# A change to a kernel

A Trainium2 kernel in raw Bass. Each change is traced through the code before it is run; then its result is given, and at the end why.

## The inputs

From the reference program:

~~~python
D_MODEL = 2048
BATCH = 1
SEQ = 256
DEPTH = 2
HEAD_DIM = 128
A_WIDTH = D_MODEL // 2
A_GROUPS = A_WIDTH // 128
CHUNK = 128
B_HEADS = (D_MODEL // 2) // HEAD_DIM
B_WIDTH = B_HEADS * HEAD_DIM
DILATED_PAIRS = ((128, 1), (512, 4), (2048, 16))
ATT_BLOCK = 128
C_HEADS = D_MODEL // HEAD_DIM
C_WIDTH = C_HEADS * HEAD_DIM
D_FF = 4 * D_MODEL
N_EVEN = (DEPTH + 1) // 2
N_ODD = DEPTH // 2
RMS_EPS = 1e-6
LN_EPS = 1e-5
kernel_name = "hybrid_gmlp_dilated_stickbreak_trunk"
_drawn_inputs = setup_inputs
def setup_inputs(seed: int = 0) -> dict:
    key = jax.random.key(seed)
    ks = jax.random.split(key, 16)
    f32 = jnp.float32
    def nrm(k, shape, scale):
        return jax.random.normal(k, shape, f32) * scale
    def gain(k, shape):
        return 1.0 + 0.02 * jax.random.normal(k, shape, f32)
    return {
        "x": jax.random.normal(ks[0], (BATCH, SEQ, D_MODEL), f32),
        "norm_pre_mix": gain(ks[1], (DEPTH, D_MODEL)),
        "norm_post_mix": gain(ks[2], (DEPTH, D_MODEL)),
        "norm_pre_ffn": gain(ks[3], (DEPTH, D_MODEL)),
        "norm_post_ffn": gain(ks[4], (DEPTH, D_MODEL)),
        "ab_w_in": nrm(ks[5], (N_EVEN, D_MODEL, 2 * A_WIDTH + 3 * B_WIDTH), D_MODEL ** -0.5),
        "sgu_ln_g": gain(ks[6], (N_EVEN, A_WIDTH)),
        "sgu_ln_b": nrm(ks[7], (N_EVEN, A_WIDTH), 0.02),
        "sgu_w": nrm(ks[8], (N_EVEN, A_GROUPS, CHUNK, CHUNK), CHUNK ** -0.5),
        "sgu_b": 1.0 + nrm(ks[9], (N_EVEN, A_GROUPS, CHUNK), 0.1),
        "ab_w_out": nrm(ks[10], (N_EVEN, A_WIDTH + B_WIDTH, D_MODEL), (A_WIDTH + B_WIDTH) ** -0.5),
        "sb_w_in": nrm(ks[11], (N_ODD, D_MODEL, 3 * C_WIDTH), D_MODEL ** -0.5),
        "sb_w_out": nrm(ks[12], (N_ODD, C_WIDTH, D_MODEL), C_WIDTH ** -0.5),
        "ffn_w1": nrm(ks[13], (DEPTH, D_MODEL, D_FF), D_MODEL ** -0.5),
        "ffn_w2": nrm(ks[14], (DEPTH, D_FF, D_MODEL), D_FF ** -0.5),
    }
def setup_inputs(seed=0):
    import zlib
    import numpy as np
    out = dict(_drawn_inputs(seed))
    spreads = {}
    factors = {'norm_post_mix': 2.941,
     'norm_pre_ffn': 3.245,
     'norm_post_ffn': 10.363,
     'sgu_ln_g': 6.931,
     'sgu_ln_b': 7.124}
    for name, (base, spread) in spreads.items():
        noise = np.random.default_rng([zlib.crc32(name.encode()), seed]).standard_normal(out[name].shape)
        drawn = base * np.exp(spread * noise) if base else spread * noise
        out[name] = __import__('jax').numpy.asarray(drawn.astype(out[name].dtype))
    for name, factor in factors.items():
        out[name] = (out[name] * factor).astype(out[name].dtype)
    return out
~~~

## The kernel

This version passes the check below. Parts that the changes do not touch are left out, as marked.

~~~python
from contextlib import ExitStack
import numpy as np
import concourse.bass as bass
from concourse import mybir
F32 = mybir.dt.float32
F32R = mybir.dt.float32r
ALU = mybir.AluOpType
ACT = mybir.ActivationFunctionType
AX = mybir.AxisListType
P = 128
T = 256
TB = T // P
D = 2048
KT = D // P
NC = 512
# ... lines 16 to 21 left out
DFF = 4 * D
FGROUPS = DFF // D
HG = 4
# ... lines 25 to 29 left out
TRI = 3 * P
FAR = 1e30
ROW_HALVES = [(b, slice(h * D // 2, (h + 1) * D // 2)) for b in range(TB) for h in range(2)]
# ... lines 33 to 49 left out
    suffix = np.where(p >= j, -1.0, 0.0)
    return np.concatenate([np.eye(P), suffix, -np.ones((P, P)), far, count, mask], axis=1).astype(np.float32)
def trunk_kernel(nc, x_in, pre_mix, post_mix, pre_ffn, post_ffn, ab_w_in, ln_g, ln_b, sgu_w, sgu_b,
                 ab_w_out, sb_w_in, sb_w_out, ffn_w1, ffn_w2, shapes, out):
    ctx = ExitStack()
    with ctx:
        def sb(name, shape, dt=F32):
            return ctx.enter_context(nc.sbuf_tensor(name, shape, dt))
        def sem(name):
# ... lines 59 to 66 stand in the diff
        w_hi = sb("w_hi", [P, RING, 2, NC], F32R)
        w_lo = sb("w_lo", [P, RING, 2, NC], F32R)
        gpost = sb("gpost", [P, D])
        cst = sb("cst", [P, 3 * TRI + 3 * P])
        gpre = sb("gpre", [P, 4 * KT])
        qT = sb("qT", [P, HG, T])
        kT = sb("kT", [P, HG, T])
        v_sb = sb("v_sb", [P, TB, NC])
        soft_hi = sb("soft_hi", [P, 2, TRI], F32R)
        soft_lo = sb("soft_lo", [P, 2, TRI], F32R)
        sum_mats = sb("sum_mats", [P, 2 * P], F32R)
        zs = sb("zs", [P, HG, TRI])
        tmp = sb("tmp", [P, HG, TRI])
        ssy = sb("ssy", [P, TB, 4])
        ssx = sb("ssx", [P, TB, 2])
        rst = sb("rst", [P, 10])
        neg_half = sb("neg_half", [P, 2])
        warm = sb("warm", [P, 2])
        rs_bc = sb("rs_bc", [P, T])
        bn = sb("bn", [P, TB, 2, 6])
        bna = sb("bna", [P, TB, 2])
        mx = sb("mx", [P, 2, HG])
        den = sb("den", [P, 2, HG])
        rden = sb("rden", [P, 2, HG])
# ... lines 91 to 103 stand in the diff
        rs_tiles = rs_bc[:, :].unsqueeze(1).broadcast_to([P, HG, T])
        gated = [junk[:, i * 512:(i + 1) * 512].rearrange("p (g t) -> p g t", t=T) for i in (1, 2)]
        lng_b, lnb_b = gpost[:, 0:A_W], gpost[:, A_W:D]
        def bank2(b):
            return ps[:, 2 * b:2 * b + 2, :]
        def bank2_tiles(b):
            return bank2(b).rearrange("p b (f t) -> p (b f) t", t=T)
        s_x = [sem(f"s_x{i}") for i in range(3)]
        s_id = sem("s_id")
# ... lines 113 to 127 left out
        post_done = sem("post_done")
# ... lines 129 to 133 left out
        s_pow = sem("s_pow")
# ... lines 135 to 138 left out
        s_yg = sem("s_yg")
        s_ysum = sem("s_ysum")
        s_yl = sem("s_yl")
        s_xupd = sem("s_xupd")
        s_dve = sem("s_dve")
        s_rep = sem("s_rep")
        s_rt = sem("s_rt")
        s_tr = sem("s_tr")
# ... lines 147 to 153 stand in the diff
        s_zs = sem("s_zs")
        s_sm = sem("s_sm")
        s_ex = sem("s_ex")
        s_pn = sem("s_pn")
        s_pT = sem("s_pT")
        s_pc = sem("s_pc")
        s_ab = sem("s_ab")
        s_sp = sem("s_sp")
# ... lines 162 to 172 left out
        def _(sp):
            def load_quarter(u, q, w, k0, col):
                if not (isinstance(u, int) and u == 0):
                    sp.wait_ge(lo_ready, 8 * u + (2 * q - 6))
                src = w[bass.ds(k0 + 4 * P * q, 4 * P), bass.ds(col, NC)].rearrange("(k p) n -> p k n", p=P)
# ... lines 178 to 181 left out
            def load_out(u0, w):
                at = 0
                for u, s in OUT_ORDER:
                    if s % 2 == 0:
                        sp.wait_ge(lo_ready, 8 * u0 + 2 * at - 6)
                        src = w[4 * P * (s // 2):4 * P * (s // 2 + 1), u * NC:(u + 1) * NC]
# ... lines 188 to 190 left out
            def load_gain(gain, layer, free_after):
                sp.wait_ge(post_done, free_after)
# ... lines 193 to 250 left out
        def _(pool):
            nc.gpsimd.memset(rs_bc[:, :], 0.0).then_inc(s_warm, 1)
# ... lines 253 to 255 left out
            def power(cols):
# ... lines 257 to 259 left out
                nc.gpsimd.tensor_tensor(rst[:, cols], rst[:, cols], neg_half[:, 0:cols.stop - cols.start], ALU.pow
                                        ).then_inc(s_pow, 1)
# ... lines 262 to 267 left out
            for layer in range(LAYERS):
                for cols in (rs_y0, rs_y1, rs_x):
                    power(cols)
                pool.wait_ge(s_xupd, 2 * X_PARTS * (2 * layer + 1))
                nc.gpsimd.memset(y_sb[:, :, :], 0.0).then_inc(s_y0, 1)
# ... lines 273 to 275 left out
        def _(act):
# ... lines 277 to 291 left out
            def unit(u, post, extras=None, first=1):
                for t in range(first, TICKS):
                    for f in (extras or {}).get(t, []):
                        f()
                    conv_at(u, t)
                post()
                if not (isinstance(u, int) and u == UNITS - 1):
                    conv(u + 1, 4)
            def unit_finished(u):
                act.wait_ge(pe_ticks, 8 * u + 8)
            def nothing():
                pass
            def evacuate(k, j):
                act.wait_ge(s_tr, 8 * k + j + 1)
                b = 2 + j if j < 6 else j - 4
                for i in range(2):
                    kt = 2 * j + i
                    last = nc.scalar.activation(act_hi[:, kt, :], ps[:, b, i * T:(i + 1) * T], ACT.Copy,
                                                scale=gpre[:, k * KT + kt:k * KT + kt + 1])
                last.then_inc(s_ehi, 1)
# ... lines 312 to 356 left out
            def l0_copy_pT(n):
                act.wait_ge(s_pT, n + 1)
                b = 2 * (n % 2)
                nc.scalar.activation(tmp[:, b:b + 2, :], ps[:, 6:8, 0:TRI], ACT.Copy).then_inc(s_pc, 1)
            def o_hi(n, b, tile):
                act.wait_ge(s_o, n + 1)
                nc.scalar.activation(hid_hi[:, bass.ds(tile, 2), :],
                                     ps[:, 6 + b, :].rearrange("p (h t) -> p h t", t=T), ACT.Copy).then_inc(s_ohi, 1)
# ... lines 365 to 380 left out
            def l1_soft_hi(b, grp):
                act.wait_ge(s_sp, 2 * grp + (b + 1))
                nc.scalar.activation(soft_hi[:, :, :], tmp[:, 2:4, :], ACT.Copy).then_inc(s_sphi, 1)
# ... lines 384 to 392 left out
            def qkv_group(u, extras):
                for i in range(3):
                    unit(u + i, nothing, {t - 8 * i: f for t, f in extras.items() if 8 * i < t < 8 * i + 8})
            def sum_squares_psum(u0, c):
                for b in range(TB):
                    if b:
                        act.wait_ge(s_yg, 6 * (u0 == U_OUT1) + 2 * c + 1)
                    square_y(ps[:, 2 * OUT_BUF[c] + b, :], c, b)
            def out_phase(u0, extras, k):
                for t in range(1, 28):
                    for f in extras.get(t, []):
                        f()
                    if t in OUT_POST:
                        act.wait_ge(pe_ticks, 8 * u0 + t)
                        sum_squares_psum(u0, OUT_POST[t])
                    conv_at(u0 + t // 8, t % 8)
                def ready(b):
                    if b == 0:
                        act.wait_ge(s_block0, k)
                    else:
                        act.wait_ge(pe_ticks, 8 * u0 + 32)
# ... lines 414 to 438 stand in the diff
                def ready(b, j=3):
                    act.wait_ge(s_ysum, 8 * layer + 2 * j + b + 1)
                for j in range(3):
                    def post(j=j):
# ... lines 443 to 449 stand in the diff
            def load_gain_rows(i, g, l, signal):
                act.dma_start(tmp[i * KT:(i + 1) * KT, HG - 1, 0:P], g[l].rearrange("(k p) -> k p", p=P)
                              ).then_inc(signal, 16)
            load_gain_rows(0, pre_mix, 0, s_row0)
            act.dma_start(ident, shapes[:, 0:P]).then_inc(s_id, 16)
            act.dma_start(cst[:, P:3 * P], shapes[:, P:3 * P]).then_inc(s_ones, 16)
            act.wait_ge(s_half, 1)
            nc.scalar.activation(warm[:, :], neg_half[:, :], ACT.Gelu)
# ... lines 458 to 461 left out
            nc.scalar.activation(gpre[:, 0:KT], ps[:, 0, 0:KT], ACT.Copy).then_inc(s_prep, 1)
            act.wait_ge(s_prep, 1)
            fill(0, 0)
            def gelu_v(j):
                unit_finished(j)
                act.wait_ge(s_pow, 1)
                for b in range(TB):
                    last = nc.scalar.activation(va_n[:, b, j * NC:(j + 1) * NC], ps[:, 2 * j + b, :], ACT.Gelu,
                                                scale=rst[:, 6 + b:7 + b])
                last.then_inc(act_post, 1)
            def gelu_u(j):
                act.wait_ge(post_done, 3 + j)
                nc.scalar.activation(uT[:, 4 * j:4 * j + 4, :], (qT, kT)[j][:, :, :], ACT.Gelu).then_inc(act_post, 1)
            def gate_hi(m):
                act.wait_ge(s_gate, m + 1)
                nc.scalar.activation(hid_hi[:, 2 * m:2 * m + 2, :],
                                     gated[m % 2], ACT.Copy).then_inc(s_ghi, 1)
            def small_parts():
                act.wait_ge(s_prepT, 2)
                nc.scalar.activation(gpre[:, KT:4 * KT], ps[:, 5, KT:4 * KT], ACT.Copy).then_inc(s_prep, 1)
                act.wait_ge(s_prepT, 4)
                act.wait_ge(s_ssx, 4)
                nc.scalar.activation(sgu_wT, ps[:, 6:8, :].rearrange("p b (g i) -> p (b g) i", i=P), ACT.Copy
# ... lines 485 to 493 left out
            def suffix_matrices():
                nc.scalar.activation(sum_mats[:, :], cst[:, P:3 * P], ACT.Copy).then_inc(s_sums, 1)
# ... lines 496 to 501 left out
        def _(dve):
            steps, powers = [0], [0]
            def chain(ins):
                steps[0] += 1
                ins.then_inc(s_dve, 1)
                dve.wait_ge(s_dve, steps[0])
            def conv(u, t):
                dve.wait_ge(hi_ready, 8 * u + (t + 1))
                h = 2 * (t % 2)
                nc.vector.tensor_tensor(w_lo[:, t % RING, :, :], w_raw[:, t // 2, h:h + 2, :],
                                        w_hi[:, t % RING, :, :].bitcast(F32), ALU.subtract).then_inc(lo_ready, 1)
# ... lines 513 to 517 left out
            def unit(u, post, extras=None, first=1):
                for t in range(first, TICKS):
                    for f in (extras or {}).get(t, []):
                        f()
                    conv_at(u, t)
                post()
                if not (isinstance(u, int) and u == UNITS - 1):
                    conv(u + 1, 4)
            def unit_finished(u):
                dve.wait_ge(pe_ticks, 8 * u + 8)
            def rsqrt(dst, src, scale, eps):
                nc.vector.tensor_scalar(dst, src, scale, eps, ALU.mult, ALU.add).then_inc(s_mean, 1)
                powers[0] += 1
                dve.wait_ge(s_pow, powers[0])
# ... lines 532 to 535 left out
            def update_x(k, b, power, parts):
                dve.wait_ge(s_pow, power)
                dve.wait_ge(s_yl, 2 * k - 1 + b)
                for i in parts:
                    cols = slice(i * D // X_PARTS, (i + 1) * D // X_PARTS)
                    nc.vector.scalar_tensor_tensor(x_sb[:, b, cols], y_sb[:, b, cols], rst[:, 2 + b:3 + b],
                                                   x_sb[:, b, cols], ALU.mult, ALU.add).then_inc(s_xupd, 1)
            def evacuate(k, j):
                dve.wait_ge(s_ehi, 8 * k + j + 1)
                b = 2 + j if j < 6 else j - 4
                for i in range(2):
                    kt = 2 * j + i
                    last = nc.vector.scalar_tensor_tensor(
                        act_lo[:, kt, :], ps[:, b, i * T:(i + 1) * T], gpre[:, k * KT + kt:k * KT + kt + 1],
                        act_hi[:, kt, :].bitcast(F32), ALU.mult, ALU.subtract)
                last.then_inc(s_elo, 1)
            def fill(k, u):
                for j in range(8):
                    if k == 0 or 1 <= j < 5:
                        conv(u, j)
                    if k == 0 or j >= 1:
# ... lines 557 to 566 stand in the diff
                return raise_power(nc.vector.tensor_scalar(rst[:, 6:8], rst[:, 4:6], 1.0 / D, RMS_EPS,
                                                           ALU.mult, ALU.add))
            def scale_rows(power):
                dve.wait_ge(s_pow, power)
                for b in range(TB):
                    nc.vector.tensor_scalar(rs_rep[:, b, :], minus_ones, rst[:, 6 + b:7 + b], -1.0,
# ... lines 573 to 579 stand in the diff
                chain(nc.vector.tensor_scalar(rst[:, 0:2], rst[:, 0:2], 1.0 / D, RMS_EPS, ALU.mult, ALU.add))
                def mean_y(b):
                    dve.wait_ge(s_ssy, 8 * (k - 1) + 7 + b)
                    return raise_power(nc.vector.tensor_scalar(rst[:, 2 + b:3 + b], ssy[:, b, 3:4], 1.0 / D,
                                                               rst[:, b:b + 1], ALU.mult, ALU.add))
                take(0, 0)
                power = mean_y(0)
                take(0, 1)
                update_x(k, 0, power, range(X_PARTS))
# ... lines 589 to 591 left out
                power = mean_y(1)
                take(1, 1)
                dve.sem_inc(post_done, 1)
                if k == 4:
                    update_x(k, 1, power, range(X_PARTS))
                    return
                update_x(k, 1, power, range(2))
# ... lines 599 to 601 left out
                update_x(k, 1, power, range(2, X_PARTS))
                fill(k, u)
            def l0_scores(h, head):
                dve.wait_ge(s_sc, head + 1)
                dve.wait_ge(s_cst, 16)
                nc.vector.scalar_tensor_tensor(zs[:, h, :], far_c, -(2.0 ** -(head + 1)), ps[:, 6 + h % 2, 0:TRI],
                                               ALU.mult, ALU.add).then_inc(s_zs, 1)
# ... lines 609 to 614 left out
            def l0_less_max(grp):
                dve.wait_ge(s_sm, 4 * grp + 2)
                for i, z in enumerate(halves(zs)):
                    m = mx[:, i, :].unsqueeze(2).broadcast_to([P, HG, z.shape[2]])
                    nc.vector.tensor_tensor(z, z, m, ALU.subtract).then_inc(s_sm, 1)
# ... lines 620 to 623 left out
            def l0_normalise(grp):
# ... lines 625 to 627 left out
                for i, z in enumerate(halves(zs)):
                    m = rden[:, i, :].unsqueeze(2).broadcast_to([P, HG, z.shape[2]])
                    nc.vector.tensor_tensor(z, z, m, ALU.mult).then_inc(s_pn, 1)
            def o_lo(n, b, tile):
                dve.wait_ge(s_ohi, n + 1)
                nc.vector.tensor_tensor(hid_lo[:, bass.ds(tile, 2), :], ps[:, 6 + b, :].rearrange("p (h t) -> p h t", t=T),
                                        hid_hi[:, bass.ds(tile, 2), :].bitcast(F32), ALU.subtract).then_inc(s_olo, 1)
# ... lines 635 to 640 left out
            def l1_scores(h, grp):
                dve.wait_ge(s_sc, 4 * grp + (L0_HEADS + h + 1))
                nc.vector.tensor_tensor(zs[:, h, :], ps[:, 6 + h % 2, 0:TRI], mask_c, ALU.add).then_inc(s_zs, 1)
            def l1_softplus(b, grp):
                dve.wait_ge(s_ab, 6 * grp + 3 * b + 3)
                nc.vector.scalar_tensor_tensor(tmp[:, 2:4, :], zs[:, 2 * b:2 * b + 2, :], 0.0, tmp[:, 0:2, :],
                                               ALU.max, ALU.add).then_inc(s_sp, 1)
            def l1_exponent(b, grp):
                dve.wait_ge(s_S, 2 * grp + (b + 1))
                for z, sums in ((zs[:, 2 * b:2 * b + 2, 0:T], ps[:, 6, :]), (zs[:, 2 * b:2 * b + 2, T:TRI], ps[:, 7, 0:T])):
                    last = nc.vector.tensor_tensor(z, z, sums.rearrange("p (h t) -> p h t", h=2), ALU.add)
                last.then_inc(s_e, 1)
# ... lines 653 to 664 left out
            def qkv_group(u, extras):
                def post_q():
                    unit_finished(u)
                    nc.vector.scalar_tensor_tensor(qT[:, :, :], bank2_tiles(0), SCALE, rs_tiles, ALU.mult, ALU.mult
                                                   ).then_inc(post_done, 1)
                def post_k():
                    unit_finished(u + 1)
                    nc.vector.tensor_tensor(kT[:, :, :], bank2_tiles(1), rs_tiles, ALU.mult).then_inc(post_done, 1)
                def post_v():
                    unit_finished(u + 2)
                    for b in range(TB):
                        last = nc.vector.tensor_scalar(v_sb[:, b, :], ps[:, 4 + b, :], rst[:, 6 + b:7 + b], None, ALU.mult)
                    last.then_inc(post_done, 1)
                for i, post in enumerate((post_q, post_k, post_v)):
                    unit(u + i, post, {t - 8 * i: f for t, f in extras.items() if 8 * i < t < 8 * i + 8})
            def out_phase(u0, extras, k):
                def post(c, t):
                    dve.wait_ge(pe_ticks, 8 * u0 + t)
                    dve.wait_ge(s_gp, 16 * k)
                    cols = slice(c * NC, (c + 1) * NC)
                    for b in (1, 0):
                        if b == 0:
                            dve.wait_ge(s_ssy, 8 * (k - 1) + 2 * c + 1)
                        ins = nc.vector.tensor_tensor(y_sb[:, b, cols], ps[:, 2 * OUT_BUF[c] + b, :], gpost[:, cols],
                                                      ALU.mult)
                        ins.then_inc(s_yg, 1)
                    dve.wait_ge(s_ssy, 8 * (k - 1) + 2 * c + 2)
                    dve.wait_ge(s_yg, 6 * (k // 2) + 2 * c + 2)
                    dve.sem_inc(post_done, 1)
                for t in range(1, 28):
                    for f in extras.get(t, []):
                        f()
                    if t in OUT_POST:
                        post(OUT_POST[t], t)
                    conv_at(u0 + t // 8, t % 8)
                def take(b, step):
                    if step:
                        cols = slice(3 * NC, 4 * NC)
                        nc.vector.tensor_tensor(y_sb[:, b, cols], ps[:, b, :], gpost[:, cols], ALU.mult
                                                ).then_inc(s_yl, 1)
                        dve.wait_ge(s_yl, 2 * k - 1 + b)
# ... lines 706 to 738 stand in the diff
                total = [junk[:, b * NC:(b + 1) * NC] for b in range(TB)]
                def complete(j, b):
                    if j:
                        dve.wait_ge(s_ssy, 8 * (k - 1) + 2 * (j - 1) + b + 1)
                    nc.vector.tensor_tensor(total[b], y_sb[:, b, j * NC:(j + 1) * NC], ps[:, 2 * (j % 2) + b, :],
                                            ALU.add).then_inc(s_ysum, 1)
                    dve.wait_ge(s_ysum, 8 * layer + 2 * j + b + 1)
                def gained(j, b):
                    dve.wait_ge(s_gp, 16 * k)
                    cols = slice(j * NC, (j + 1) * NC)
                    return nc.vector.tensor_tensor(y_sb[:, b, cols], total[b], gpost[:, cols], ALU.mult)
                for j in range(3):
                    def post(j=j):
                        unit_finished(u3 + j)
                        dve.wait_ge(post_done, u3 + j)
                        for b in range(TB):
# ... lines 755 to 761 stand in the diff
                    if step == 0:
                        if b == 0:
                            dve.wait_ge(s_block0, k)
                            dve.wait_ge(post_done, u3 + 3)
                        else:
                            unit_finished(u3 + 3)
                        complete(3, b)
                    else:
                        gained(3, b).then_inc(s_yl, 1)
                        dve.wait_ge(s_yl, 2 * k - 1 + b)
                transition(k, u3 + 4, take)
            dve.wait_ge(s_ones, 16)
            fill(0, 0)
            def stats_v(j):
                dve.wait_ge(act_post, j + 1)
                for b in range(TB):
                    last = nc.vector.bn_stats(bn[:, b, j, :], va_n[:, b, j * NC:(j + 1) * NC])
                last.then_inc(post_done, 1)
            def layernorm_v(step):
                if step == 0:
                    dve.wait_ge(post_done, 2)
                    for b in range(TB):
                        chain(nc.vector.bn_aggr(bna[:, b, :], bn[:, b, :, :]))
                    rsqrt(rst[:, 8:10], bna[:, :, 1], 1.0, LN_EPS)
                    for b in range(TB):
                        nc.vector.tensor_scalar(va_n[:, b, :], va_n[:, b, :], bna[:, b, 0:1], rst[:, 8 + b:9 + b],
                                                ALU.subtract, ALU.mult).then_inc(s_ln, 1)
                else:
                    dve.wait_ge(s_ln, step + 1)
                    dve.wait_ge(s_sgub, 32)
                    g = (lng_b if step == 1 else lnb_b).unsqueeze(1).broadcast_to([P, TB, A_W])
                    nc.vector.tensor_tensor(va_n, va_n, g, ALU.mult if step == 1 else ALU.add).then_inc(s_ln, 1)
            def post_u(j):
                unit_finished(2 + j)
                nc.vector.tensor_tensor((qT, kT)[j][:, :, :], bank2_tiles(j), rs_tiles, ALU.mult).then_inc(post_done, 1)
            mixed = junk[:, 0:512].rearrange("p (g c i) -> p g c i", g=2, i=P)
            def gate(m):
# ... lines 799 to 804 left out
                nc.vector.tensor_tensor(mixed, ps[:, 6 + m % 2, :].rearrange("p (g c i) -> p g c i", g=2, i=P), bias,
                                        ALU.add).then_inc(s_sgt, 1)
                dve.wait_ge(s_sgt, m + 1)
                nc.vector.tensor_tensor(gated[m % 2], junk[:, 0:512].rearrange("p (g t) -> p g t", t=T),
                                        uT[:, 2 * m:2 * m + 2, :], ALU.mult).then_inc(s_gate, 1)
            def gate_lo(m):
                dve.wait_ge(s_ghi, m + 1)
                nc.vector.tensor_tensor(hid_lo[:, 2 * m:2 * m + 2, :], gated[m % 2],
                                        hid_hi[:, 2 * m:2 * m + 2, :].bitcast(F32), ALU.subtract).then_inc(s_glo, 1)
# ... lines 814 to 831 left out
        def _(pe):
            def mm(dst, lhsT, rhs, start, stop):
                return nc.tensor.matmul(dst, lhsT, rhs, start=start, stop=stop, skip_group_check=True)
            def tick_tokens(buf, s, slot, hi, lo, ready):
                pe.wait_ge(lo_ready, ready)
                for i in range(2):
                    kt = 2 * s + i
                    for b in range(TB):
# ... lines 840 to 842 left out
                        last = mm(dst, lo[:, kt, tok], w_hi[:, slot, i, :], False, kt == KT - 1)
                last.then_inc(pe_ticks, 1)
            def tick_features(buf, s, slot, hi, lo, ready):
                pe.wait_ge(lo_ready, ready)
                for i in range(2):
                    kt = 2 * s + i
                    for f in range(4):
# ... lines 850 to 852 left out
                        last = mm(dst, w_lo[:, slot, i, cols], hi[:, kt, :], False, kt == KT - 1)
                last.then_inc(pe_ticks, 1)
            def closing_ticks(buf, u):
                for b in range(TB):
                    for s in range(4, TICKS):
                        if b == 0:
                            pe.wait_ge(lo_ready, 8 * u + s + 1)
                        for i in range(2):
                            kt = 2 * s + i
                            dst, tok, slot = ps[:, 2 * buf + b, :], slice(b * P, (b + 1) * P), s % RING
                            mm(dst, hid_hi[:, kt, tok], w_hi[:, slot, i, :], False, False)
                            mm(dst, hid_hi[:, kt, tok], w_lo[:, slot, i, :], False, False)
                            last = mm(dst, hid_lo[:, kt, tok], w_hi[:, slot, i, :], False, kt == KT - 1)
                        if b == 1:
                            last.then_inc(pe_ticks, 1)
                    if b == 0:
                        last.then_inc(s_block0, 1)
            def unit(u, tick, buf, hi=act_hi, lo=act_lo, fresh=None, extras=None, before=None, closing=False):
                need = u if fresh is not None else u - 1
                if not (isinstance(need, int) and need <= 0):
                    pe.wait_ge(post_done, need)
                for s in range(TICKS):
                    for f in (extras or {}).get(s, []):
                        f()
                    if fresh is not None:
                        late_transposes(fresh, s)
                        pe.wait_ge(s_elo, 8 * fresh + s + 1)
                    if closing and s == 4:
                        closing_ticks(buf, u)
                        break
                    if before is not None:
                        before(s)
                    tick(buf, s, s % RING, hi, lo, 8 * u + (s + 1))
            def transpose_pair(j, b):
                bank = 2 + j if j < 6 else j - 4
                for i in range(2):
                    kt = 2 * j + i
                    last = nc.tensor.transpose(ps[:, bank, i * T + b * P:i * T + (b + 1) * P],
                                               x_sb[:, b, kt * P:(kt + 1) * P], ident)
                return last
# ... lines 893 to 910 stand in the diff
                    if s in (0, 1, 3):
                        pe.wait_ge(s_x[(s + 1) // 2], 16)
                else:
                    pairs = {1: (4, 5, 6), 2: (7,)}.get(s, ())
                    if s == 1:
                        pe.wait_ge(s_xupd, 2 * X_PARTS * k)
                for j in pairs:
                    if j >= 6:
                        pe.wait_ge(s_elo, 8 * k + j - 5)
# ... lines 920 to 926 stand in the diff
                for b in range(TB):
                    last = nc.tensor.transpose(ps[:, 4, b * P:(b + 1) * P], rs_rep[:, b, :], ident)
                last.then_inc(s_rt, 1)
            def l0_scores(h, head):
                if h >= 2:
                    pe.wait_ge(s_zs, head - 1)
                if h == 0:
                    pe.wait_ge(post_done, 7 + 3 * (head // 4))
                b = 6 + h % 2
                mm(ps[:, b, 0:P], qT[:, h, 0:P], kT[:, h, 0:P], True, True)
                mm(ps[:, b, P:TRI], qT[:, h, P:T], kT[:, h, :], True, True).then_inc(s_sc, 1)
            def l0_pT(n):
# ... lines 939 to 942 left out
                for i in range(2):
                    for c in range(3):
                        last = nc.tensor.transpose(ps[:, 6 + i, c * P:(c + 1) * P],
                                                   zs[:, 2 * (n % 2) + i, c * P:(c + 1) * P], ident)
                last.then_inc(s_pT, 1)
            def values(b, w):
                for i in range(2):
                    vh = slice((2 * b + i) * P, (2 * b + i + 1) * P)
                    mm(ps[:, 6 + b, i * T:(i + 1) * T], v_sb[:, 0, vh], w[:, i, 0:T], i == 0, False)
                    last = mm(ps[:, 6 + b, i * T + P:(i + 1) * T], v_sb[:, 1, vh], w[:, i, T:TRI], False, True)
                last.then_inc(s_o, 1)
# ... lines 954 to 961 left out
            def l1_scores(h, grp):
                if h >= 2:
                    pe.wait_ge(s_zs, 4 * grp + (L0_HEADS + h - 1))
                if h == 0:
                    pe.wait_ge(post_done, 3 * grp + (U_IN1 + 3))
# ... lines 967 to 969 left out
                mm(ps[:, b, T:TRI], kT[:, h, P:T], qT[:, h, P:T], True, True).then_inc(s_sc, 1)
            def l1_suffix(b, grp):
# ... lines 972 to 977 left out
                early_q1 = early.rearrange("p (h t) -> p h t", h=2)[:, :, P:T]
                late = ps[:, 7, 0:T]
                suffix_r, ones_r = sum_mats[:, 0:P], sum_mats[:, P:2 * P]
                for z, first in ((soft_hi, True), (soft_lo, False)):
                    mm(early, suffix_r, z[:, :, 0:T], first, False)
                    mm(early_q1, ones_r, z[:, :, T:TRI], False, not first)
                    last = mm(late, suffix_r, z[:, :, T:TRI], first, not first)
                last.then_inc(s_S, 1)
# ... lines 986 to 993 left out
            def qkv_group(u, extras, fresh=None):
                for i, tick in enumerate((tick_features, tick_features, tick_tokens)):
                    unit(u + i, tick, i, fresh=fresh if i == 0 else None,
                         extras={t - 8 * i: f for t, f in extras.items() if 8 * i <= t < 8 * i + 8})
            def out_phase(u0, extras, ready):
                for t, (u, s) in enumerate(OUT_ORDER):
                    for f in extras.get(t, []):
                        f()
                    if s == 0:
                        pe.wait_ge(post_done, u0 + (1 if u == 3 else 0 if u == 2 else -1))
                    if t < 6 or t in (18, 19):
                        for semaphore, value in ready(s):
                            pe.wait_ge(semaphore, value)
                    if t == 28:
                        closing_ticks(OUT_BUF[u], u0 + 3)
# ... lines 1009 to 1038 stand in the diff
            pe.wait_ge(s_id, 16)
            pe.wait_ge(s_row0, 16)
            nc.tensor.transpose(ps[:, 0, 0:KT], gain_rows[0:KT], ident[0:KT, 0:KT]).then_inc(s_prepT, 1)
            def small_parts():
                pe.wait_ge(s_rows, 48)
                nc.tensor.transpose(ps[:, 5, 0:4 * KT], gain_rows, ident[0:4 * KT, 0:4 * KT]).then_inc(s_prepT, 1)
                pe.wait_ge(s_tril, 1)
                for g in range(GROUPS):
                    last = nc.tensor.transpose(ps[:, 6 + g // 4, (g % 4) * P:(g % 4 + 1) * P], sgu_nat[:, g, :], ident)
                    if g % 4 == 3:
                        last.then_inc(s_prepT, 1)
            def mix(m):
# ... lines 1051 to 1055 left out
                for i in range(2):
                    g = 2 * m + i
                    for c in range(TB):
                        last = mm(ps[:, 6 + m % 2, i * T + c * P:i * T + (c + 1) * P],
                                  va_n[:, c, g * P:(g + 1) * P], sgu_wT[:, g, :], True, True)
                last.then_inc(s_mix, 1)
            pe.wait_ge(s_prep, 1)
            unit(0, tick_tokens, 0, fresh=0)
            unit(1, tick_tokens, 1, extras={2: [lambda: transpose_scales(0)], 5: [small_parts]})
            unit(2, tick_features, 0)
            unit(3, tick_features, 1)
# ... lines 1067 to 1101 left out
~~~

## The check

Each version is built for the chip and then run in the instruction-level simulator with its race detector on. The run must end, and the outputs must be finite and agree with the reference within bounds. A version can fail by a data race, a semaphore race, a deadlock, NaN or inf, wrong values, a read of memory that it has not written, or a refusal by the build. The simulator fills memory that was never written with NaN and refuses most reads of bytes that still belong to an earlier tile.

## Change 1, to the kernel above

~~~diff
--- before.py
+++ after.py
@@ -59,8 +59,7 @@
             return ctx.enter_context(nc.semaphore(name))
         x_sb = sb("x_sb", [P, TB, D])
         y_sb = sb("y_sb", [P, TB, D])
-        act_hi = sb("act_hi", [P, KT, T], F32R)
-        act_lo = sb("act_lo", [P, KT, T], F32R)
+        act_pair = sb("act_pair", [P, KT, 2, T], F32R)
         hid_hi = sb("hid_hi", [P, KT, T], F32R)
         hid_lo = sb("hid_lo", [P, KT, T], F32R)
         w_raw = sb("w_raw", [P, QUARTERS, 4, NC])
@@ -91,13 +90,15 @@
         ps = ctx.enter_context(nc.psum_tensor("ps", [P, 8, 512], F32))
         ident, minus_ones = cst[:, 0:P], cst[:, 2 * P:3 * P]
         far_c, count_c, mask_c = (cst[:, 3 * P + i * TRI:3 * P + (i + 1) * TRI] for i in range(3))
+        act_hi, act_lo = act_pair[:, :, 0, :], act_pair[:, :, 1, :]
         va_n = y_sb[:, 0, :].rearrange("p (b c) -> p b c", b=TB)
         uT = y_sb[:, 1, :].rearrange("p (f t) -> p f t", t=T)
         sgu_nat = v_sb[:, :, :].rearrange("p b (g j) -> p (b g) j", j=P)
         sgu_bb = v_sb[:, :, :].rearrange("p b (g j) -> p (b g) j", j=P)
         sgu_wT = zs[:, :, :].rearrange("p h c -> p (h c)")[:, 0:GROUPS * P].rearrange("p (g i) -> p g i", i=P)
         gain_rows = tmp[0:4 * KT, HG - 1, 0:P]
-        relu_t, sq_t = qT, kT
+        relu_tok, sq_tok = (t[:, :, :].rearrange("p h t -> p (h t)").rearrange("p (b n) -> p b n", b=TB)
+                            for t in (qT, kT))
         junk = tmp[:, 0:HG, :].rearrange("p h c -> p (h c)")
         junk_x = zs[:, 0:HG, :].rearrange("p h c -> p (h c)")
         rs_rep = junk[:, 0:T].rearrange("p (b j) -> p b j", b=TB)
@@ -147,7 +148,8 @@
         s_ehi = sem("s_ehi")
         s_elo = sem("s_elo")
         s_y0 = sem("s_y0")
-        f_relu, f_sq, f_hi = sem("f_relu"), sem("f_sq"), sem("f_hi")
+        f_relu, f_sq, f_turned, f_hi = sem("f_relu"), sem("f_sq"), sem("f_turned"), sem("f_hi")
+        s_scales = sem("s_scales")
         s_ln = sem("s_ln")
         s_mix, s_sgt, s_gate, s_ghi, s_glo = (sem(n) for n in ("s_mix", "s_sgt", "s_gate", "s_ghi", "s_glo"))
         s_sc = sem("s_sc")
@@ -414,25 +416,28 @@
                 transition(k, u0 + 4, [ps[:, b, :] for b in range(TB)], ready)
             def ffn(u0, layer):
                 f0 = 16 * layer
-                def up(g, jj, par):
-                    u, f = u0 + 8 * g + 2 * jj + par, f0 + 4 * g + 2 * jj + par
-                    def post():
-                        act.wait_ge(f_relu, f + 1)
-                        act.wait_ge(post_done, u)
-                        nc.scalar.activation(sq_t[:, :, :], relu_t[:, :, :], ACT.Square).then_inc(f_sq, 1)
-                        act.wait_ge(f_sq, f + 1)
-                        nc.scalar.activation(hid_hi[:, bass.ds(8 * jj + 4 * par, 4), :], sq_t[:, :, :], ACT.Copy
-                                             ).then_inc(f_hi, 1)
-                    unit(u, post)
+                def square(f):
+                    act.wait_ge(f_relu, f + 1)
+                    nc.scalar.activation(sq_tok, relu_tok, ACT.Square).then_inc(f_sq, 1)
+                def turned_hi(g, j):
+                    act.wait_ge(f_turned, f0 + 4 * g + (j + 1))
+                    nc.scalar.activation(hid_hi[:, 4 * j:4 * j + 4, :], bank2_tiles(2 + j % 2), ACT.Copy
+                                         ).then_inc(f_hi, 1)
                 def group_up(g):
-                    with act.Fori(0, 2) as jj:
-                        for par in range(2):
-                            up(g, jj, par)
-                with act.Fori(0, FGROUPS - 1) as g:
+                    for j in range(4):
+                        unit(u0 + 8 * g + j, lambda: square(f0 + 4 * g + j),
+                             {3: [lambda: turned_hi(g, j - 1)]} if j else None)
+                def first_down(g):
+                    return {3: [lambda: turned_hi(g, 3)]}
+                def group_down(g):
+                    unit(u0 + 8 * g + 4, nothing, first_down(g))
+                    with act.Fori(1, 4) as j:
+                        unit(u0 + 8 * g + 4 + j, nothing)
+                group_up(0)
+                group_down(0)
+                with act.Fori(1, FGROUPS - 1) as g:
                     group_up(g)
-                    with act.Fori(0, 2) as jj:
-                        for par in range(2):
-                            unit(u0 + 8 * g + 4 + 2 * jj + par, nothing)
+                    group_down(g)
                 group_up(FGROUPS - 1)
                 total = [junk[:, b * NC:(b + 1) * NC] for b in range(TB)]
                 u = u0 + 8 * (FGROUPS - 1) + 4
@@ -443,7 +448,7 @@
                         for b in range(TB):
                             ready(b, j)
                             square_y(total[b], j, b)
-                    unit(u + j, post)
+                    unit(u + j, post, first_down(FGROUPS - 1) if j == 0 else None)
                 for t in range(1, 4):
                     conv_at(u + 3, t)
                 transition(2 * layer + 2, u + 4, total, ready)
@@ -557,10 +562,12 @@
                         evacuate(k, j)
                     if k and j == 5:
                         power = mean_x(k)
-                    if k and j == 6:
+                    if k == 2 and j == 6:
                         scale_rows(power)
-                if k:
+                if k == 2:
                     scale_tiles(k)
+                elif k:
+                    dve.wait_ge(s_pow, power)
             def mean_x(k):
                 dve.wait_ge(s_ssx, 4 * (k + 1))
                 chain(nc.vector.tensor_reduce(rst[:, 4:6], ssx[:, :, :], AX.X, ALU.add))
@@ -573,7 +580,8 @@
                                             ALU.mult, ALU.mult).then_inc(s_rep, 1)
             def scale_tiles(k):
                 dve.wait_ge(s_rt, k + 1)
-                chain(nc.vector.tensor_copy(rs_bc[:, :], ps[:, 4, 0:T]))
+                nc.vector.tensor_copy(rs_bc[:, :], ps[:, 4, 0:T]).then_inc(s_scales, 1)
+                dve.wait_ge(s_scales, k + 1)
             def transition(k, u, take):
                 dve.wait_ge(s_ssy, 8 * (k - 1) + 6)
                 chain(nc.vector.tensor_reduce(rst[:, 0:2], ssy[:, :, 0:3], AX.X, ALU.add))
@@ -706,33 +714,38 @@
                 transition(k, u0 + 4, take)
             def ffn(u0, layer):
                 f0 = 16 * layer
-                def up(g, jj, par):
-                    u, f = u0 + 8 * g + 2 * jj + par, f0 + 4 * g + 2 * jj + par
-                    def post():
-                        unit_finished(u)
-                        nc.vector.scalar_tensor_tensor(relu_t[:, :, :], bank2_tiles(par), 0.0, rs_tiles,
-                                                       ALU.max, ALU.mult).then_inc(f_relu, 1)
-                        dve.wait_ge(f_hi, f + 1)
-                        tiles = bass.ds(8 * jj + 4 * par, 4)
-                        nc.vector.tensor_tensor(hid_lo[:, tiles, :], sq_t[:, :, :], hid_hi[:, tiles, :].bitcast(F32),
-                                                ALU.subtract).then_inc(post_done, 1)
-                    unit(u, post)
+                def relu(g, j):
+                    u, f = u0 + 8 * g + j, f0 + 4 * g + j
+                    unit_finished(u)
+                    for b in range(TB):
+                        last = nc.vector.tensor_scalar(relu_tok[:, b, :], ps[:, 2 * (j % 2) + b, :], 0.0,
+                                                       rst[:, 6 + b:7 + b], ALU.max, ALU.mult)
+                    last.then_inc(f_relu, 1)
+                def turned_lo(g, j):
+                    dve.wait_ge(f_hi, f0 + 4 * g + (j + 1))
+                    tiles = slice(4 * j, 4 * j + 4)
+                    nc.vector.tensor_tensor(hid_lo[:, tiles, :], bank2_tiles(2 + j % 2), hid_hi[:, tiles, :].bitcast(F32),
+                                            ALU.subtract).then_inc(post_done, 1)
                 def group_up(g):
-                    with dve.Fori(0, 2) as jj:
-                        for par in range(2):
-                            up(g, jj, par)
-                def add_y(u, chunk, par):
+                    for j in range(4):
+                        unit(u0 + 8 * g + j, lambda: relu(g, j), {4: [lambda: turned_lo(g, j - 1)]} if j else None)
+                def first_down(g):
+                    return {4: [lambda: turned_lo(g, 3)]}
+                def add_y(g, j):
+                    u = u0 + 8 * g + 4 + j
                     unit_finished(u)
                     dve.wait_ge(post_done, u)
-                    ys = y_sb[:, :, bass.ds(chunk, NC)]
-                    return nc.vector.tensor_tensor(ys, ys, bank2(par), ALU.add)
-                with dve.Fori(0, FGROUPS - 1) as g:
+                    ys = y_sb[:, :, j * NC:(j + 1) * NC]
+                    nc.vector.tensor_tensor(ys, ys, bank2(j % 2), ALU.add).then_inc(post_done, 1)
+                def group_down(g):
+                    for j in range(4):
+                        unit(u0 + 8 * g + 4 + j, lambda: add_y(g, j), first_down(g) if j == 0 else None)
+                group_up(0)
+                dve.wait_ge(s_y0, layer + 1)
+                group_down(0)
+                with dve.Fori(1, FGROUPS - 1) as g:
                     group_up(g)
-                    dve.wait_ge(s_y0, layer + 1)
-                    with dve.Fori(0, 2) as jj:
-                        for par in range(2):
-                            u = u0 + 8 * g + 4 + 2 * jj + par
-                            unit(u, lambda: add_y(u, 2 * NC * jj + NC * par, par).then_inc(post_done, 1))
+                    group_down(g)
                 group_up(FGROUPS - 1)
                 u3 = u0 + 8 * (FGROUPS - 1) + 4
                 k = 2 * layer + 2
@@ -755,7 +768,7 @@
                             complete(j, b)
                         gained(j, 0)
                         gained(j, 1).then_inc(post_done, 1)
-                    unit(u3 + j, post)
+                    unit(u3 + j, post, first_down(FGROUPS - 1) if j == 0 else None)
                 for t in range(1, 4):
                     conv_at(u3 + 3, t)
                 def take(b, step):
@@ -893,18 +906,24 @@
             def transposes(k, u):
                 def updated(b, j):
                     pe.wait_ge(s_xupd, 2 * X_PARTS * (k - 1) + X_PARTS * b + j // 2 + 1)
+                def keep_busy(bank, n):
+                    for _ in range(n):
+                        mm(ps[:, bank, :], hid_hi[:, 0, 0:P], hid_hi[:, 0:2, :], True, True)
                 pe.wait_ge(post_done, u - 1)
                 for j in (2, 3, 4, 5):
                     if j % 2 == 0:
                         updated(0, j)
                     transpose_pair(j, 0)
+                keep_busy(0 if k == 2 else 2, 6)
                 pe.wait_ge(post_done, u)
                 for j in (0, 1):
                     transpose_pair(j, 0)
                 for j in range(4):
                     if j % 2 == 0:
+                        keep_busy(0, 2)
                         updated(1, j)
                     transpose_pair(j, 1).then_inc(s_tr, 1)
+                keep_busy(0, 3)
             def late_transposes(k, s):
                 if k == 0:
                     pairs = (0, 1) if s == 0 else (s + 1,) if s < 7 else ()
@@ -920,7 +939,7 @@
                     if k == 0 or j >= 6:
                         transpose_pair(j, 0)
                     transpose_pair(j, 1).then_inc(s_tr, 1)
-                if k and s == 4:
+                if k == 2 and s == 4:
                     transpose_scales(k)
             def transpose_scales(k):
                 pe.wait_ge(s_rep, 2 * (k + 1))
@@ -1009,30 +1028,34 @@
                         break
                     tick_tokens(OUT_BUF[u], s, t % RING, hid_hi, hid_lo, 8 * u0 + t + 1)
             def ffn(u0, k):
-                def up(g):
-                    with pe.Fori(0, 2) as jj:
-                        for par in range(2):
-                            unit(u0 + 8 * g + 2 * jj + par, tick_features, par)
-                def down_pairs(g):
-                    with pe.Fori(0, 2) as jj:
-                        for par in range(2):
-                            down_unit(g, jj, par)
-                def down_unit(g, jj, par, closing=False):
-                    def hidden_ready(s):
-                        if s % 2 == 0:
-                            pe.wait_ge(post_done, u0 + 8 * g + (s // 2 + 1))
-                    unit(u0 + 8 * g + 4 + 2 * jj + par, tick_tokens, par, hid_hi, hid_lo,
-                         before=hidden_ready, closing=closing)
-                unit(u0, tick_features, 0, fresh=k)
-                for j in range(1, 4):
-                    unit(u0 + j, tick_features, j % 2)
-                down_pairs(0)
+                def turn(g, j):
+                    pe.wait_ge(f_sq, f0 + 4 * g + (j + 1))
+                    for b in range(TB):
+                        for f in range(4):
+                            last = nc.tensor.transpose(ps[:, 4 + 2 * (j % 2) + f // 2,
+                                                          (f % 2) * T + b * P:(f % 2) * T + (b + 1) * P],
+                                                       sq_tok[:, b, f * P:(f + 1) * P], ident)
+                    last.then_inc(f_turned, 1)
+                def up(g, first=0):
+                    for j in range(first, 4):
+                        unit(u0 + 8 * g + j, tick_tokens, j % 2, extras={2: [lambda: turn(g, j - 1)]} if j else None)
+                def down(g, last=False):
+                    for j in range(4):
+                        def hidden_ready(s):
+                            if s % 2 == 0:
+                                pe.wait_ge(post_done, u0 + 8 * g + (s // 2 + 1))
+                        unit(u0 + 8 * g + 4 + j, tick_tokens, j % 2, hid_hi, hid_lo,
+                             extras={2: [lambda: turn(g, 3)]} if j == 0 else None,
+                             before=hidden_ready, closing=last and j == 3)
+                f0 = 8 * (k - 1)
+                unit(u0, tick_tokens, 0, fresh=k)
+                up(0, 1)
+                down(0)
                 with pe.Fori(1, FGROUPS - 1) as g:
                     up(g)
-                    down_pairs(g)
+                    down(g)
                 up(FGROUPS - 1)
-                for j in range(4):
-                    down_unit(FGROUPS - 1, j // 2, j % 2, closing=j == 3)
+                down(FGROUPS - 1, True)
             pe.wait_ge(s_warm, 1)
             for _ in range(WARM_UP):
                 mm(ps[:, 1, 0:T], rs_bc[:, 0:P], rs_bc[:, :], True, True)
~~~

### Trace

1. The diff, in order.
- Allocation: `act_pair [P, KT, 2, T]` replaces `act_hi`/`act_lo`, with the same bytes. Both names become views.
- Views: `relu_tok`/`sq_tok` are token-major `[P, 2, 512]` views of `qT`/`kT`.
- Semaphores: `f_turned` and `s_scales` are added.
- ACT `ffn`: `square`, `turned_hi`, and unrolled groups with `first_down`.
- DVE `fill`: `scale_rows`/`scale_tiles` run only for `k == 2`; other nonzero k wait `s_pow`.
- DVE `scale_tiles`: the copy increments `s_scales` and waits for `k + 1`.
- DVE `ffn`: `relu`, `turned_lo`, `add_y(g, j)`.
- PE `transposes`: `keep_busy` matmuls into bank 0 or 2.
- PE `late_transposes`: `transpose_scales` only for `k == 2`.
- PE `ffn`: up units use `tick_tokens`; `turn` transposes into banks 4-7.

2. Views. `act_pair[:, :, 0, :]` is 16*2*256*4 = 32 KiB in all, equal to the two former tensors. Slices such as `act_hi[:, kt, :]` stay 256 contiguous floats in the same dtype, with partitions from dim 0. `relu_tok` regroups 4*256 as 2*512, which is contiguous. The generator unpacks into two names. Nothing is wrong here.

3. Up unit j, arithmetic. `tick_tokens` puts block b in bank `2 * buf + b`, and `relu` reads `ps[:, 2 * (j % 2) + b, :]`, so the banks agree. The per-token scale is `rst[:, 6 + b:7 + b]`, written through `mean_x` and the power; `elif k: dve.wait_ge(s_pow, power)` orders it. One PSUM input with an immediate and a [P,1] scalar is legal on VectorE. `turn` writes feature f, block b at bank `4 + 2 * (j % 2) + f // 2`, column `(f % 2) * T + b * P`. `bank2_tiles(2 + j % 2)` reads those banks as four [P, T] tiles, so the layout agrees.

4. Can the new handshake block itself in k = 1 (f0 = 0)? ACT's `square(0)` follows `f_relu` >= 1, after PE finishes unit u0. PE runs ticks 0 and 1 of u0+1, then `turn(0, 0)` waits `f_sq` >= 1. ACT reaches `turned_hi(0, 0)` at t = 3 and waits `f_turned` >= 1; DVE reaches `turned_lo(0, 0)` at t = 4 and waits `f_hi` >= 1, then increments `post_done`. No printed wait in that chain points backward. The `conv_at` body is left out.

5. Reuse. Could `relu(1)` overwrite `relu_tok` while ACT squares it? DVE has waited `f_hi` >= 1, which follows `square(0)` on ACT. Could `square(1)` overwrite `sq_tok` under PE's transposes? ACT waited `f_turned` >= 1. Could `turn(g, 2)` overwrite banks 4-5 early? It sits in unit u0+8g+3, whose start needs `post_done` >= u0+8g+2, which includes `turned_lo(g, 0)`. For `turn(0, 0)`, the banks held fresh transposes, all evacuated by unit u0's `s_elo` waits. Each of these closes.

6. `post_done` across a group. Up j is counted in unit j+1. `turned_lo(g, 3)` at t = 4 of the first down unit gives u0+8g+4, which `hidden_ready(6)` needs before tiles 12..15, and which `add_y(g, 0)` needs. Down posts add four more. The next group's first unit needs u0+8g+7, which is `add_y(g, 2)`, the last reader of banks 0-1. In the last group `first_down(FGROUPS - 1)` is passed on ACT and DVE, and PE does `turn(g, 3)` in `down`. The counts agree. The lambdas run inside their own trip, so late binding does no harm. PE's `f0 = 8 * (k - 1)` gives 0 and 16, matching `16 * layer`.

7. `keep_busy`. For k = 2 the wait `post_done` >= u-1 covers the chunk-2 read of banks 0-1, while chunk 3 sits in banks 2-3, so bank 0 is free. For odd k, the last chunk is in banks 0-1 (`take` reads `ps[:, b, :]`), so bank 2 is used; earlier chunks' posts wait `s_ssy` and `s_yg` before `post_done`. After `post_done` >= u bank 0 is free, and the next unit starts it afresh. `hid_hi` was already a matmul operand, and its next writer follows later PE increments. 512 moving columns fill one bank exactly, within the Trainium skill's PSUM limit for one matmul. Nothing fails here.

8. The scale path now runs for fewer k. Do its counts follow? Lines:
- `scale_rows`: two `tensor_scalar(...).then_inc(s_rep, 1)` per call (TB = 2).
- `transpose_scales(k)`: `pe.wait_ge(s_rep, 2 * (k + 1))`, then one increment of `s_rt`.
- `scale_tiles(k)`: `dve.wait_ge(s_rt, k + 1)`, then one increment of `s_scales`, then `dve.wait_ge(s_scales, k + 1)`.
Formerly k = 0, 1, 2, 3 each ran it, and the thresholds 2, 4, 6, 8 and 1, 2, 3, 4 matched one pass per k.

9. By hand with the new conditions.
- k = 0: `transpose_scales(0)` stands in PE's unit 1; the DVE call for k = 0 is left out, but the old thresholds fix it at one pass. After it `s_rep` = 2, `s_rt` = 1, `s_scales` = 1.
- k = 1: `if k == 2 and j == 6` is false, `if k == 2: scale_tiles(k)` is false, and `if k == 2 and s == 4` is false. The counts stay at 2, 1, 1.
- k = 2: `scale_rows` raises `s_rep` to 4. PE at s = 4 calls `transpose_scales(2)`, which waits `s_rep` >= 6. DVE calls `scale_tiles(2)`, which waits `s_rt` >= 3 while it is 1.

10. Can anything else supply the missing two? The only printed increment of `s_rep` is in `scale_rows`, and its next call would be for a later k, behind DVE's own wait. `s_rt` rises only in `transpose_scales`, where PE is stopped. Extra increments in an omitted line would also have existed before the change and would have made the k = 1 wait of 4 or the k = 2 wait of 6 pass too early there. Even past these two waits, `s_scales` is new, is incremented only in `scale_tiles`, and would be 2 against a required 3. So three waits at k = 2 are each unreachable by count.

11. Does something fail before k = 2? The k = 1 FFN, traced in steps 3 to 6, runs on consistent values. The first transposes with `keep_busy` (k = 1, then k = 2) also close in step 7.

12. Weighing. The handshake, the views and the filler matmuls hold. The scale path is now run at k = 0 and 2, yet its thresholds are still indexed by k as if k = 1 ran. On every schedule PE stops at `s_rep` >= 6 with 4 available and DVE stops at `s_rt` >= 3 with 1. ACT and the loads then stop behind them. The forecast is a deadlock at the start of layer 1.

Verdict before the run: it deadlocks (chance of passing: 3 in 100).

### Result

The version deadlocked.

~~~text
DeadlockException: Deadlock detected!
simulate(): machine quiescent with 17 timeline(s) still parked — deadlock:
  The program has branches, so an instruction said to be still to come may never run.
  Core 0: PE is stuck at I-11083 (Matmult, kernel.py:947):
~~~

## Trying a fix

Steps 8 to 10 found this fault: PE's Matmult at kernel.py:947 is the transpose in `transpose_scales(2)`, behind `s_rep` >= 6 with 4 available. A repair can count passes, k // 2 + 1, in that wait and in DVE's waits on `s_rt` and `s_scales`.

~~~diff
--- before.py
+++ after.py
@@ -580,7 +580,7 @@
                                             ALU.mult, ALU.mult).then_inc(s_rep, 1)
             def scale_tiles(k):
-                dve.wait_ge(s_rt, k + 1)
+                dve.wait_ge(s_rt, k // 2 + 1)
                 nc.vector.tensor_copy(rs_bc[:, :], ps[:, 4, 0:T]).then_inc(s_scales, 1)
-                dve.wait_ge(s_scales, k + 1)
+                dve.wait_ge(s_scales, k // 2 + 1)
             def transition(k, u, take):
                 dve.wait_ge(s_ssy, 8 * (k - 1) + 6)
@@ -943,5 +943,5 @@
                     transpose_scales(k)
             def transpose_scales(k):
-                pe.wait_ge(s_rep, 2 * (k + 1))
+                pe.wait_ge(s_rep, 2 * (k // 2 + 1))
                 for b in range(TB):
                     last = nc.tensor.transpose(ps[:, 4, b * P:(b + 1) * P], rs_rep[:, b, :], ident)
~~~

For k = 0 the thresholds stay 2, 1 and 1. For k = 2 they become 4, 2 and 2, exactly what the second pass supplies, so neither engine can pass on the first pass's counts. The main risk is a left-out wait still indexed by k, or a fault in layer 1 that the deadlock hid. Layer 1's FFN repeats layer 0's handshake, which the run got through, so both risks look small. Chance of passing: 88 in 100.

The patched version passed the check.

The run confirms that the three thresholds agree with the passes that remain, and that no left-out wait or later fault blocks layer 1 or spoils its values; the patched version was not run on a chip. The patch cures the fault, adds no order beyond the intended handshake and gives up no part of the change. The `s_rt` and `s_scales` hunks were not tested apart from the `s_rep` hunk. The printed lines show no other place to mend.

## Why change 1 failed

A semaphore wait can end only if the increments that are really issued reach its threshold, so a threshold has to count passes, not the index that selects them. The rule comes from the code's arithmetic. Before the change a pass at every k made the two counts the same. A chip would hang too: the Trainium skill's page on debugging hangs lists unsatisfiable semaphore waits as a cause (not run).

The trace in hindsight. The forecast was right, by the true cause. Steps 8 and 9 decided it, and their counts hold, as does the count for `s_scales` in step 10. One slip stands in step 2: the slice `act_pair[:, :, 0, :]` is 16 KiB per partition, and the 32 KiB belongs to the whole of `act_pair`; nothing later rests on it. A second stands in step 10: no call of `scale_rows` for a later k remains, since `if k == 2 and j == 6` guards it in `fill`; that leaves `s_rep` at 4 all the same. Step 9 inferred DVE's pass at k = 0 from the old thresholds because its call is left out. The patched version, whose waits still ask for 2, 1 and 1 at k = 0, agrees. Step 10's exclusion of unseen increments was also an inference from the old waits, and the stop at the transposes of `transpose_scales` supports it. The handshake, `post_done` counts and `keep_busy` banks in steps 4 to 7 stand unchanged in the patched version, which passed.

To carry over. When a change makes a repeated semaphore handshake run for fewer values of its index, recount every threshold computed from that index against the increments of the passes that remain, including any semaphore newly added with the old formula.
